# A change to a kernel

A Trainium2 kernel in raw Bass. Each change is traced through the code before it is run; then its result is given, and at the end why.

## The inputs

From the reference program:

~~~python
D_MODEL = 2048
BATCH = 1
SEQ = 256
DEPTH = 1
CHUNK = 64
EPS = 1e-6
SSM_EXPAND = 2
D_INNER = SSM_EXPAND * D_MODEL
SSM_HEAD_DIM = 64
SSM_HEADS = D_INNER // SSM_HEAD_DIM
SSM_GROUPS = 8
SSM_HPG = SSM_HEADS // SSM_GROUPS
SSM_STATE = 128
SSM_CONV = 4
CONV_DIM = D_INNER + 2 * SSM_GROUPS * SSM_STATE
ATTN_HEAD_DIM = 128
ATTN_Q_HEADS = 16
ATTN_KV_HEADS = 4
ATTN_QPK = ATTN_Q_HEADS // ATTN_KV_HEADS
ATTN_SCALE = ATTN_HEAD_DIM ** -0.5
IDX_HEADS = 16
IDX_HEAD_DIM = 64
IDX_SCALE = (IDX_HEAD_DIM ** -0.5) * (IDX_HEADS ** -0.5)
TOPK_MAX = 256
Q_BLOCK = 128
N_BRANCHES = 2
D_FF = 2 * D_MODEL
FFN_CONV = 3
IN_SPLITS = (D_INNER, CONV_DIM, SSM_HEADS,
             ATTN_Q_HEADS * ATTN_HEAD_DIM, ATTN_KV_HEADS * ATTN_HEAD_DIM, ATTN_KV_HEADS * ATTN_HEAD_DIM,
             IDX_HEADS * IDX_HEAD_DIM, IDX_HEAD_DIM, IDX_HEADS,
             N_BRANCHES * D_MODEL)
D_IN_PROJ = sum(IN_SPLITS)
kernel_name = "hybrid_ssd_dsa_gated_sandwich"
def setup_inputs(seed: int = 0) -> dict:
    key = jax.random.key(seed)
    ks = jax.random.split(key, 24)
    f32 = jnp.float32
    nrm = lambda k, shape, fan_in: jax.random.normal(k, shape, f32) * (fan_in ** -0.5)
    gain = lambda k: 1.0 + 0.02 * jax.random.normal(k, (DEPTH, D_MODEL), f32)
    dt0 = jnp.exp(jax.random.uniform(ks[9], (DEPTH, SSM_HEADS), f32) * (math.log(0.1) - math.log(0.001)) + math.log(0.001))
    dt_bias = dt0 + jnp.log(-jnp.expm1(-dt0))
    a_log = jnp.log(jax.random.uniform(ks[10], (DEPTH, SSM_HEADS), f32, 1.0, 16.0))
    return {
        "x": jax.random.normal(ks[0], (BATCH, SEQ, D_MODEL), f32),
        "norm_mix_pre": gain(ks[1]),
        "norm_mix_post": gain(ks[2]),
        "norm_ffn_pre": gain(ks[3]),
        "norm_ffn_post": gain(ks[4]),
        "w_in": nrm(ks[5], (DEPTH, D_MODEL, D_IN_PROJ), D_MODEL),
        "b_gate": 0.01 * jax.random.normal(ks[6], (DEPTH, N_BRANCHES * D_MODEL), f32),
        "conv_xbc_w": nrm(ks[7], (DEPTH, SSM_CONV, CONV_DIM), SSM_CONV),
        "conv_xbc_b": 0.01 * jax.random.normal(ks[8], (DEPTH, CONV_DIM), f32),
        "dt_bias": dt_bias,
        "a_log": a_log,
        "d_skip": 1.0 + 0.02 * jax.random.normal(ks[11], (DEPTH, SSM_HEADS), f32),
        "ssm_norm": 1.0 + 0.02 * jax.random.normal(ks[12], (DEPTH, D_INNER), f32),
        "w_ssm_out": nrm(ks[13], (DEPTH, D_INNER, D_MODEL), D_INNER),
        "w_attn_out": nrm(ks[14], (DEPTH, ATTN_Q_HEADS * ATTN_HEAD_DIM, D_MODEL), ATTN_Q_HEADS * ATTN_HEAD_DIM),
        "w_mix_out": nrm(ks[15], (DEPTH, D_MODEL, D_MODEL), D_MODEL),
        "w_up": nrm(ks[16], (DEPTH, D_MODEL, 2 * D_FF), D_MODEL),
        "conv_ffn_w": nrm(ks[17], (DEPTH, FFN_CONV, 2 * D_FF), FFN_CONV),
        "conv_ffn_b": 0.01 * jax.random.normal(ks[18], (DEPTH, 2 * D_FF), f32),
        "w_down": nrm(ks[19], (DEPTH, D_FF, D_MODEL), D_FF),
    }
def setup_inputs(seed=0):
    import zlib
    import numpy as np
    out = dict(_drawn_inputs(seed))
    spreads = {}
    factors = {'norm_mix_post': 3.354,
     'norm_ffn_pre': 3.55,
     'norm_ffn_post': 4.975,
     'b_gate': 8.0,
     'conv_xbc_b': 5.074,
     'd_skip': 5.215,
     'ssm_norm': 3.513,
     'conv_ffn_b': 7.095}
    for name, (base, spread) in spreads.items():
        noise = np.random.default_rng([zlib.crc32(name.encode()), seed]).standard_normal(out[name].shape)
        drawn = base * np.exp(spread * noise) if base else spread * noise
        out[name] = __import__('jax').numpy.asarray(drawn.astype(out[name].dtype))
    for name, factor in factors.items():
        out[name] = (out[name] * factor).astype(out[name].dtype)
    return out
~~~

## The kernel

This version passes the check below. Parts that the changes do not touch are left out, as marked.

~~~python
from contextlib import ExitStack
import concourse.bass as bass
from concourse import mybir
F32 = mybir.dt.float32
F32R = mybir.dt.float32r
# ... lines 6 to 11 stand in the diff
KT = D // P
D_INNER, D_FF = 4096, 4096
GROUPS, HPG, HEAD, STATE = 8, 8, 64, 128
HEADS = GROUPS * HPG
GX = D_INNER // GROUPS // P
# ... lines 17 to 20 left out
ATTN_SCALE = float(P) ** -0.5
IDX_SCALE = (64.0 ** -0.5) * (16.0 ** -0.5)
NONE = -1e30
TAKEN = -3e38
# ... lines 25 to 27 left out
C0 = B0 + GROUPS * STATE
DT0 = C0 + GROUPS * STATE
Q0 = DT0 + HEADS
K0 = Q0 + QH * P
V0 = K0 + KVH * P
QI0 = V0 + KVH * P
KI0 = QI0 + IDXH * 64
# ... lines 35 to 42 stand in the diff
PAR["skip"] = 5 * P
# ... lines 44 to 62 stand in the diff
    def link(self, ins):
        ins.then_inc(self.sem, 1)
        self.n += 1
        return self.n
    def linked(self, mark=None):
        self.eng.wait_ge(self.sem, (self.n if mark is None else mark) + self.shift)
    def enter(self, i, first, per):
        self.start, self.per, self.shift = self.n, per, (i - first) * per
# ... lines 71 to 73 left out
def build(nc, x, norm_mix_pre, norm_mix_post, norm_ffn_pre, norm_ffn_post, w_in, b_gate, conv_xbc_w,
# ... lines 75 to 77 left out
    with ctx:
        def sem(name):
            return ctx.enter_context(nc.semaphore(name))
        ARENA = 207 * 1024 + 512
        base = (nc.sbuf_base + 63) // 64 * 64
        ctx.enter_context(nc.sbuf_tensor("arena", [P, ARENA // 4], F32))
        K = 1024
        def place(name, shape, dt, at):
            size = 2 if dt == BF16 else 4
            for s in shape[1:]:
                size *= s
            at = (at + 31) // 32 * 32
            assert at + size <= ARENA, name
            return nc.alloc_sbuf_tensor_at(name, shape, dt, offset=base + at), at + size
        RH, RY, RO, RG = 0, 32 * K, 96 * K, 128 * K
        RR = 160 * K
        raw, at = place("raw", [P, 4, 4, 256], F32, RR)
        w_hi, at = place("w_hi", [P, 4, 2, 256], F32R, at)
        w_lo, at = place("w_lo", [P, 4, 2, 256], F32R, at)
        tmp, at = place("tmp", [P, 2, T], F32, at)
        par, at = place("par", [P, PAR_COLS], F32, at)
        ident, at = place("ident", [P, P], F32, at)
        ones, at = place("ones", [P, P], F32, at)
# ... lines 101 to 106 stand in the diff
        rstd, at = place("rstd", [P, T], F32, at)
# ... lines 108 to 128 stand in the diff
        cs, at = place("cs", [64, T], F32, at)
        cs_split, at = place("cs_split", [64, 2, T], F32R, at)
        assert at <= RY + 64 * K
        small, at = place("small", [64, 4], F32, RY + 20 * K)
        v_t, at = place("v_t", [P, 2, T], F32, at)
        q_idx, at = place("q_idx", [P, 2, 2, T], F32, at)
        rel, at = place("rel", [P, 2, 3 * P], F32, at)
        assert at <= RY + 32 * K
        k_t, at = place("k_t", [P, KVH, T], F32, RG)
        v_tok, at = place("v_tok", [P, KVH, T], F32, at)
        sel, at = place("sel", [16, HPG, P], F32R, at)
        cs_g, at = place("cs_g", [16, GROUPS, T], F32R, at)
        dw_tok, at = place("dw_tok", [P, 2, P], F32, at)
        ncs_tok, at = place("ncs_tok", [P, 2, HEADS], F32, at)
        score, at = place("score", [P, 3 * P], F32, at)
        best, at = place("best", [P, 2, 8], F32, at)
        lg, at = place("lg", [P, 3 * P], F32, at)
        prob, at = place("prob", [P, 3 * P], F32, at)
        prob_t, at = place("prob_t", [P, 3 * P], F32, at)
        stats, at = place("stats", [P, 8], F32, at)
        q_st, at = place("q_st", [P, 2, T], F32, at)
        k_st, at = place("k_st", [P, T], F32, at)
        v_st, at = place("v_st", [P, T], F32, at)
        dt_st, at = place("dt_st", [P, 2, HPG], F32, at)
        ncs_st, at = place("ncs_st", [P, 2, HPG], F32, at)
        assert at <= RG + 32 * K, at - RG
        xc, at = place("xc", [P, GX, T], F32, RY)
        bc, at = place("bc", [P, 2, T], F32, at)
        zs, at = place("zs", [P, GX, T], F32, at)
        yx, at = place("yx", [P, GX, T], F32, at)
        xdt, at = place("xdt", [P, 2, 4 * P], F32, at)
        cb, at = place("cb", [P, 3 * P], F32, at)
        dec, at = place("dec", [P, 2, 3 * P], F32, at)
        mt, at = place("mt", [P, 2, 3 * P], F32, at)
        upad, at = place("upad", [P, 2, T + 4], F32, at)
        cc, at = place("cc", [P, 2, T], F32, at)
        th, at = place("th", [P, 2, T], F32, at)
        assert at <= RY + 32 * K, at - RY
        fpad, at = place("fpad", [P, 2, 2, T + 4], F32, RH)
        fcc, at = place("fcc", [P, 2, T], F32, at)
        fg, at = place("fg", [P, T], F32, at)
        fa, at = place("fa", [P, T], F32, at)
        bank = [ctx.enter_context(nc.psum_tensor(f"bank{b}", [P, 512], F32)) for b in range(8)]
        misc, sums, y_ps = bank[5], bank[6], bank[7]
        raw_in = [sem(f"raw_in{s}") for s in range(4)]
        hi_done, lo_done, half_used = sem("hi_done"), sem("lo_done"), sem("half_used")
        main_out, tile_out = sem("main_out"), sem("tile_out")
        misc_ready, misc_read = sem("misc_ready"), sem("misc_read")
        x_in = [sem("x_in0"), sem("x_in1")]
        par_in, small_in, skip_in, cs_in, x_again_in = (sem(n) for n in (
            "par_in", "small_in", "skip_in", "cs_in", "x_again_in"))
        consts, skip_rows, par_mm, par_out, par_half = (sem(n) for n in (
            "consts", "skip_rows", "par_mm", "par_out", "par_half"))
        x_sq, x_rms, x_norm, xt_mm, h_out, h_split = (sem(n) for n in (
            "x_sq", "x_rms", "x_norm", "xt_mm", "h_out", "h_split"))
        dt_step, scored, mask_set = sem("dt_step"), sem("scored"), sem("mask_set")
        staged_attn, staged_ssd = sem("staged_attn"), sem("staged_ssd")
        lg_done, exp_done, prob_done, o_hi = sem("lg_done"), sem("exp_done"), sem("prob_done"), sem("o_hi")
        tap_first, taps, tanhs, silus = sem("tap_first"), sem("taps"), sem("tanhs"), sem("silus")
        sums_ready, dec_done, mt_done, y_mm, y_out = (sem(n) for n in (
            "sums_ready", "dec_done", "mt_done", "y_mm", "y_out"))
        gated, sq_done, sq_added, rms_done, rstd_done = (sem(n) for n in (
# ... lines 191 to 201 stand in the diff
            return par[:, at:at + 1] if isinstance(at, int) else par[:, bass.ds(at, 1)]
        def tile_of(tensor, n):
            if isinstance(n, int):
                return tensor[:, n, :]
            return tensor[:, bass.ds(n, 1), :].rearrange("p a t -> p (a t)")
        def rows_of(a):
            return a.rearrange("a (t p) -> (a t) p" if len(a.shape) == 2 else "a k (t p) -> (a k t) p", p=P)
        out_rows = out.rearrange("a (s p) d -> p (a s) d", p=P)
# ... lines 210 to 212 left out
        def _(sp):
            for s in range(2):
                sp.dma_start(x_rows[:, s, :], x_view[:, s, :]).then_inc(x_in[s], 16)
# ... lines 216 to 220 left out
            wmix = w_mix_out.rearrange("a (t p) c -> p (a t) c", p=P)
            wdown = w_down.rearrange("a (t p) c -> p (a t) c", p=P)
            def slot_free(u):
                sp.wait_ge(lo_done, 2 * u - 6)
            def plain(w, m, c, u, s):
                slot_free(u)
                for k in (1, 0):
                    sp.dma_start(raw[:, s, 2 * k:2 * k + 2, :],
                                 w[:, 4 * m + 2 * k:4 * m + 2 * k + 2, bass.ds(c, 256)]).then_inc(raw_in[s], 16)
            def two(w, m, g, u, s):
                slot_free(u)
# ... lines 232 to 237 stand in the diff
                sp.dma_start(raw[:, :, :, 64 * n:64 * n + 64].rearrange("p s t c -> p (s t) c"),
                             win[:, :, c:c + 64]).then_inc(raw_in[n], 16)
            u = 4
            for c in ([V0, V0 + 256] + [QI0 + 256 * p for p in range(4)] + [K0, K0 + 256]):
                for m in range(4):
                    plain(win, m, c, u + m, m)
# ... lines 244 to 255 left out
            with sp.Fori(0, 16) as i:
                for m in range(4):
                    plain(win, m, i * 256 + GATE0, i * 4 + (u + m), m)
            u = HALF["O"] // 2
            with sp.Fori(0, 8) as i:
                for m in range(8):
                    plain(wssm, m, i * 256, i * 12 + (u + m), m % 4)
# ... lines 263 to 284 stand in the diff
            links = Links(pool, pool_link)
            link, linked = links.link, links.linked
            sel_f, _ = place("sel_f", [16, HPG, P], F32, RO)
            pool.memset(ident[:], 0.0)
            pool.memset(ones[:], 1.0)
# ... lines 290 to 317 left out
            def stage_ssd(i):
# ... lines 319 to 323 left out
                src = tile_of(cs_g, i)
                pool.tensor_copy(cs_st[:], src.bitcast(F32)).then_inc(staged_ssd, 1)
            pool.wait_ge(tile_out, 20)
# ... lines 327 to 329 left out
            with pool.Fori(1, GROUPS) as i:
                pool.wait_ge(misc_ready, i * MISC_S + (MISC_Q - MISC_S + 7))
# ... lines 332 to 334 left out
            with pool.Fori(0, GROUPS) as i:
                for n in range(3):
                    pool.wait_ge(sq_done, i * 4 + (n + 2))
                    if n:
# ... lines 339 to 368 stand in the diff
                r0, n = PAR[name], src.shape[0]
                for b in range(r0 // P, (r0 + n - 1) // P + 1):
                    lo, hi = max(r0, b * P), min(r0 + n, b * P + P)
                    act.dma_start(par_rows[lo - b * P:hi - b * P, b, :], src[lo - r0:hi - r0, :]).then_inc(par_in, 16)
                    loads += 1
            assert loads == PAR_LOADS, loads
# ... lines 375 to 377 left out
            def split(i, per, c):
                slot, m = (c // 2) % 4, c % 2
                if m == 0:
                    act.wait_ge(raw_in[slot], i * (LOADS * 2 * per) + 16 * (LOADS * (c // 8 + 1) + FIRST_LOADS - LOADS))
                if not isinstance(i, int) or i * per + c >= 4:
                    act.wait_ge(half_used, i * per + (c - 3))
                act.activation(w_hi[:, c % 4, :, :], raw[:, slot, 2 * m:2 * m + 2, :], ACT.Copy).then_inc(hi_done, 1)
            def main_copy(i, halves, tiles, h, n, b):
                act.wait_ge(half_used, i * halves + (h + 1))
                if not isinstance(i, int) or i * tiles + n >= 2:
                    act.wait_ge(tile_out, i * tiles + (n - 1))
                act.activation(tmp[:, n % 2, :], bank[b][:, 0:T], ACT.Copy).then_inc(main_out, 1)
# ... lines 390 to 456 left out
                    act.activation(cc[:, t, :], upad[:, t, 3:3 + T], ACT.Identity, scale=col("xbc_w", tile[t] + 3 * 48),
                                   bias=col("xbc_b", tile[t])).then_inc(tap_first, 1)
# ... lines 459 to 513 left out
            with act.Fori(0, GROUPS) as i:
                for j in range(16):
# ... lines 516 to 522 left out
                    if j == 7:
                        act.wait_ge(misc_ready, i + (MISC_G + 1))
                        act.activation(rms[:], misc[:, 0:T], ACT.Sqrt, scale=1.0 / 512,
                                       bias=eps[:, 0:1]).then_inc(misc_read, 1)
                    if 10 <= j < 14:
                        act.wait_ge(yn_done, i * 4 + (j - 9))
                        dst = y_s[:, bass.ds(i * 4 + (j - 10), 1), 0:T].rearrange("p a t -> p (a t)")
# ... lines 530 to 535 left out
            def merged_hi(i):
                for t in range(2):
                    act.wait_ge(yn_done, i * 2 + (33 + t))
                    dst = h_s[:, 2 * i + t, 0:T] if isinstance(i, int) else (
                        h_s[:, bass.ds(i * 2 + t, 1), 0:T].rearrange("p a t -> p (a t)"))
                    act.activation(dst, yn[:, t, :], ACT.Copy, scale=0.5).then_inc(yn_hi, 1)
            def branch_turn(i, before):
                for j in range(24):
# ... lines 544 to 546 left out
                    if j in (2, 4, 6, 8):
                        g = i * 2 + ((j - 2) // 4 * 16 + (j - 2) // 2 % 2)
                        act.activation(tile_of(gate, g), tile_of(gate, g), ACT.Tanh, scale=0.5,
                                       bias=col("gate_b", g)).then_inc(gate_tanh, 1)
                    if j in (15, 23):
                        for t in range(2):
                            n = 2 * (j // 16) + t
                            main_copy(i, 24, 4, H + j, N + n, n)
            branch_turn(0, None)
            with act.Fori(1, 8) as i:
# ... lines 557 to 597 stand in the diff
                    act.wait_ge(tile_out, f * 2 + (N + t + 1))
                    act.activation(fcc[:, t, :], fpad[:, k, t, 2:2 + T], ACT.Identity,
                                   scale=col("ffn_w", f + (2 * 64 + 32 * t)), bias=col("ffn_b", f + 32 * t)).then_inc(f_first, 1)
# ... lines 601 to 603 left out
            def ffn_hi(f):
                act.wait_ge(f_act, f + 1)
                dst = y_s[:, f, 0:T] if isinstance(f, int) else y_s[:, bass.ds(f, 1), 0:T].rearrange("p a t -> p (a t)")
                act.activation(dst, fa[:], ACT.Copy).then_inc(f_hi, 1)
            def ffn_turn(i, peeled):
                for k in range(2):
                    f = i * 2 + (k - 1)
                    for j in range(8):
                        split(i, 16, H + 8 * k + j + LEAD)
                        if not (peeled and k == 0):
                            if j == 0:
                                ffn_first(f, 1 - k)
                            if j == 2:
                                ffn_gelu(f)
                            if j == 4:
                                ffn_hi(f)
                    for t in range(2):
                        main_copy(i, 16, 4, H + 8 * k + 7, N + 2 * k + t, 2 * k + t)
            ffn_turn(0, True)
            with act.Fori(1, 16) as i:
                ffn_turn(i, False)
            ffn_first(31, 1)
            ffn_gelu(31)
            ffn_hi(31)
# ... lines 628 to 651 stand in the diff
            link, linked = links.link, links.linked
            def lo(i, per, c):
                dve.wait_ge(hi_done, i * per + (c + 1))
                dve.tensor_tensor(w_lo[:, c % 4, :, :], raw[:, (c // 2) % 4, 2 * (c % 2):2 * (c % 2) + 2, :],
                                  w_hi[:, c % 4, :, :].bitcast(F32), ALU.subtract).then_inc(lo_done, 1)
            def evac(i, per, n, b, dst):
                dve.wait_ge(main_out, i * per + (n + 1))
                dve.tensor_tensor(dst, bank[b][:, T:2 * T], tmp[:, n % 2, :], ALU.add).then_inc(tile_out, 1)
# ... lines 660 to 663 left out
            for s in range(2):
                dve.tensor_scalar(diag[:, s, :], ident[:], eps[:, 6 + s:7 + s], None, ALU.mult).then_inc(x_norm, 1)
# ... lines 666 to 674 left out
            marks = []
# ... lines 676 to 794 left out
            def conv_taps(i, k, tile):
                mark = [0, 0]
                for n in (2, 1, 0):
                    for t in range(2):
# ... lines 799 to 802 left out
                        ins = dve.scalar_tensor_tensor(out=cc[:, t, :], in0=upad[:, t, n:n + T],
                                                       scalar=col("xbc_w", tile[t] + n * 48), in1=cc[:, t, :],
# ... lines 805 to 893 left out
            def scaled(dst_t, src, scale_col):
                dve.scalar_tensor_tensor(out=yn[:, dst_t, :], in0=src, scalar=scale_col, in1=rstd[:],
                                         op0=ALU.mult, op1=ALU.mult).then_inc(yn_done, 1)
# ... lines 897 to 907 left out
                        scaled((j + 1) % 2, tile_of(y_raw, i * 4 + (j - 9)), col("ssm_norm", i * 4 + (j - 9)))
# ... lines 909 to 958 left out
            with dve.Fori(1, 8) as i:
                links.enter(i, 1, 4)
                branch_turn(i, i - 1)
            links.leave(7)
            gated_branch(7, 1)
# ... lines 964 to 1003 stand in the diff
                mark = [0, 0]
                for n in (1, 0):
                    for t in range(2):
                        if n:
                            dve.wait_ge(f_first, f * 2 + (t + 1))
                        else:
                            linked(mark[t])
                        ins = dve.scalar_tensor_tensor(out=fcc[:, t, :], in0=fpad[:, k, t, n:n + T],
# ... lines 1012 to 1017 left out
            def ffn_product(f):
                dve.wait_ge(f_gelu, f + 1)
                dve.wait_ge(f_taps, f * 2 + 2)
                dve.tensor_tensor(fa[:], fg[:], fcc[:, 1, :], ALU.mult).then_inc(f_act, 1)
            def ffn_lo(f):
                part = (lambda c: y_s[:, f, c:c + T]) if isinstance(f, int) else (
                    lambda c: y_s[:, bass.ds(f, 1), c:c + T].rearrange("p a t -> p (a t)"))
                dve.wait_ge(f_hi, f + 1)
                dve.tensor_tensor(part(T), fa[:], part(0).bitcast(F32), ALU.subtract).then_inc(act_split, 1)
            def ffn_turn(i, peeled):
                for k in range(2):
                    f = i * 2 + (k - 1)
                    for j in range(8):
                        lo(i, 16, H + 8 * k + j + LEAD)
                        if not (peeled and k == 0):
                            if j == 1:
                                ffn_conv(f, 1 - k)
                            if j == 3:
                                ffn_product(f)
                            if j == 5:
                                ffn_lo(f)
                    for t in range(2):
                        evac(i, 4, N + 2 * k + t, 2 * k + t, fpad[:, k, t, 2:2 + T])
            ffn_turn(0, True)
            with dve.Fori(1, 16) as i:
                links.enter(i, 1, 4)
                ffn_turn(i, False)
            links.leave(15)
            ffn_conv(31, 1)
            ffn_product(31)
            ffn_lo(31)
# ... lines 1049 to 1075 stand in the diff
                pe.wait_ge(lo_done, i * per + (c + 1))
                for k in range(2):
                    for t, b in enumerate((b0, b1)):
                        w = (c % 4, k, slice(P * t, P * t + P))
                        pe.matmul(bank[b][:], w_hi[:, w[0], w[1], w[2]], src[:, k0 + k, :],
# ... lines 1081 to 1086 stand in the diff
            def h_bank(b):
                for k in range(2):
                    for s in range(2):
                        kt = 2 * b + k
                        last = mm(bank[b][:, T * k + P * s:T * k + P * s + P], x_rows[:, s, P * kt:P * kt + P],
                                  diag[:, s, :])
                last.then_inc(xt_mm, 1)
            pe.wait_ge(consts, 1)
            pe.wait_ge(par_in, 16 * PAR_LOADS)
            for b in range(4):
                last = pe.transpose(bank[6][:, P * b:P * b + P], par_rows[:, b, :], ident[:])
            last.then_inc(par_mm, 1)
# ... lines 1099 to 1229 left out
            with pe.Fori(0, GROUPS) as i:
                for k in range(2):
                    pe.wait_ge(tile_out, i * 4 + (N + 2 * k - 2))
                    for j in range(8):
                        half(i, 16, H + 8 * k + j, h_s, 2 * j, 2 * k, 2 * k + 1, j == 0)
                        if k == 0 and j == 6:
                            pe.wait_ge(sq_added, i * 3 + 3)
                            pe.wait_ge(misc_read, i + MISC_G)
                            mm(misc[:, 0:T], ones[:], sq_sum[:]).then_inc(misc_ready, 1)
            H, N = HALF["O"], TILE["O"]
            pe.wait_ge(y_split, 32)
            with pe.Fori(0, 8) as i:
                pe.wait_ge(tile_out, i * 4 + (N - 2))
                for j in range(16):
                    half(i, 24, H + j, y_s, 2 * j, 0, 1, j == 0)
                pe.wait_ge(tile_out, i * 4 + N)
                for j in range(8):
# ... lines 1247 to 1305 stand in the diff
def kernel(**inputs):
    import numpy as np
    import concourse.bacc as bacc
    from concourse.bass_utils import run_bass_kernel_spmd
    nc = bacc.Bacc("TRN2", target_bir_lowering=False, num_devices=1)
    arrays, args = {}, []
    for name in _INS:
        a = np.ascontiguousarray(inputs[name])
        arrays[f"in_{name}"] = a
        args.append(nc.dram_tensor(f"in_{name}", a.shape, mybir.dt.from_np(a.dtype), kind="ExternalInput").ap())
    args.append(nc.dram_tensor("out", (1, T, D), F32, kind="ExternalOutput").ap())
# ... lines 1317 to 1319 left out
~~~

## The check

Each version is built for the chip and then run in the instruction-level simulator with its race detector on. The run must end, and the outputs must be finite and agree with the reference within bounds. A version can fail by a data race, a semaphore race, a deadlock, NaN or inf, wrong values, a read of memory that it has not written, or a refusal by the build. The simulator fills memory that was never written with NaN and refuses most reads of bytes that still belong to an earlier tile.

## Change 1, to the kernel above

~~~diff
--- before.py
+++ after.py
@@ -6,6 +6,7 @@
 BF16 = mybir.dt.bfloat16
 ALU = mybir.AluOpType
 ACT = mybir.ActivationFunctionType
+AXIS = mybir.AxisListType
 P = 128
 T = 256
 D = 2048
@@ -35,8 +36,8 @@
 GATE0 = KI0 + 64 + IDXH
 PAR = {}
 _at = 0
-for _name, _n in (("mix_pre", 16), ("mix_post", 16), ("ffn_pre", 16), ("ffn_post", 16), ("gate_b", 32),
-                  ("xbc_b", 48), ("ssm_norm", 32), ("ffn_b", 64), ("xbc_w", 192), ("ffn_w", 192)):
+for _name, _n in (("mix_pre", 16), ("ffn_pre", 16), ("gate_b", 32), ("xbc_b", 48), ("ssm_norm", 32),
+                  ("ffn_b", 64), ("xbc_w", 192), ("ffn_w", 192)):
     PAR[_name] = _at
     _at += _n
 PAR_ROWS = _at
@@ -44,19 +45,19 @@
 PAR_COLS = 5 * P + 32
 HALF, TILE = {}, {}
 _h = _t = 0
-for _name, _pairs, _halves in (("Q", 17, 8), ("S", 40, 8), ("G", 16, 8), ("O", 16, 12), ("M", 8, 8),
-                               ("U", 32, 8), ("D", 8, 16)):
+for _name, _halves, _tiles in (("Q", 136, 34), ("S", 320, 80), ("G", 128, 32), ("O", 192, 32), ("M", 64, 8),
+                               ("U", 256, 64), ("D", 128, 8)):
     HALF[_name], TILE[_name] = _h, _t
-    _h += _pairs * _halves
-    _t += 2 * _pairs
+    _h += _halves
+    _t += _tiles
 HALVES = _h
 LEAD = 3
 FIRST_LOADS, LOADS = 1, 2
 MISC_Q = 3 + IDXH
 MISC_S = 9
 MISC_G = MISC_Q + GROUPS * MISC_S
-MISC_M = MISC_G + GROUPS
-PAR_LOADS = 14
+PAR_LOADS = 12
+WIDE = 512
 class Links:
     def __init__(self, eng, sem):
         self.eng, self.sem, self.n, self.shift, self.per = eng, sem, 0, 0, 0
@@ -101,6 +102,7 @@
         ident_b, at = place("ident_b", [P, P], BF16, at)
         tri_b, at = place("tri_b", [P, P], BF16, at)
         eps, at = place("eps", [P, 8], F32, at)
+        stat, at = place("stat", [P, 3, 16], F32, at)
         sq, at = place("sq", [P, 2, T], F32, at)
         sq_sum, at = place("sq_sum", [P, T], F32, at)
         rms, at = place("rms", [P, T], F32, at)
@@ -108,21 +110,25 @@
         cs_st, at = place("cs_st", [16, T], F32R, at)
         yn, at = place("yn", [P, 2, T], F32, at)
         h_s, _ = place("h_s", [P, KT, 2 * T], F32R, RH)
-        dn, _ = place("dn", [P, KT, T], F32, RH)
         y_s, _ = place("y_s", [P, 32, 2 * T], F32R, RY)
         y_raw, _ = place("y_raw", [P, 32, T], F32, RY + 32 * K)
         o_s, _ = place("o_s", [P, KT, 2 * T], F32R, RO)
         q_t, _ = place("q_t", [P, KT, T], F32, RO + 16 * K)
         out_t, _ = place("out_t", [P, 2, D], F32, RO)
         gate, _ = place("gate", [P, 32, T], F32, RG)
-        mo, _ = place("mo", [P, KT, T], F32, RG)
-        x2_t, _ = place("x2_t", [P, KT, T], F32, RG + 16 * K)
+        gained, _ = place("gained", [P, 2, D], F32, RG)
+        x2, _ = place("x2", [P, 2, D], F32, RG + 16 * K)
         h_t, at = place("h_t", [P, KT, T], F32, RY)
         par_rows, at = place("par_rows", [P, 6, P], F32, at)
         skip2, at = place("skip2", [32, 2], F32, at)
         diag, _ = place("diag", [P, 2, P], F32, RY + 30 * K)
         x_rows, at = place("x_rows", [P, 2, D], F32, RY + 32 * K)
-        x_again, _ = place("x_again", [P, 2, D], F32, RY)
+        x_again, at = place("x_again", [P, 2, D], F32, RY)
+        mix_gain, at = place("mix_gain", [P, D], F32, at)
+        mix_junk, at = place("mix_junk", [P, WIDE], F32, at)
+        diag2, _ = place("diag2", [P, 2, P], F32, at)
+        ffn_gain, at = place("ffn_gain", [P, D], F32, RH + 16 * K)
+        ffn_junk, _ = place("ffn_junk", [P, WIDE], F32, at)
         k_idx, at = place("k_idx", [P, T], F32, RY + 48 * K)
         dt_w, at = place("dt_w", [P, T], F32, at)
         dtv, at = place("dtv", [64, 9, T], F32, at)
@@ -191,11 +197,12 @@
             "gated", "sq_done", "sq_added", "rms_done", "rstd_done"))
         yn_done, yn_hi, y_split, gate_tanh, m_split = (sem(n) for n in (
             "yn_done", "yn_hi", "y_split", "gate_tanh", "m_split"))
-        xt2_mm, xt2_out, x2_done, h2_split = (sem(n) for n in ("xt2_mm", "xt2_out", "x2_done", "h2_split"))
+        gain_in = [sem("gain_in0"), sem("gain_in1")]
+        summed, rooted, inverted, x2_done, x2_sq = (sem(n) for n in ("summed", "rooted", "inverted", "x2_done", "x2_sq"))
+        diag2_done, h2_mm, h2_hi, h2_split = (sem(n) for n in ("diag2_done", "h2_mm", "h2_hi", "h2_split"))
         f_first, f_taps, f_gelu, f_act, f_hi, act_split = (sem(n) for n in (
             "f_first", "f_taps", "f_gelu", "f_act", "f_hi", "act_split"))
-        res_done, out_mm, out_copied, out_sent = (sem(n) for n in (
-            "res_done", "out_mm", "out_copied", "out_sent"))
+        out_done, out_sent = sem("out_done"), sem("out_sent")
         act_link, dve_link, pool_link = sem("act_link"), sem("dve_link"), sem("pool_link")
         def col(name, n):
             at = PAR[name] + n
@@ -232,6 +239,12 @@
                 for k in range(2):
                     src = w[:, 4 * m:4 * m + 4, k, bass.ds(g, 1), :].rearrange("p t g c -> p t (g c)")
                     sp.dma_start(raw[:, s, :, P * k:P * k + P], src).then_inc(raw_in[s], 16)
+            def wide(w, m, c, u, s):
+                slot_free(u)
+                for k in range(2):
+                    sp.dma_start(raw[:, s, 2 * k:2 * k + 2, :].rearrange("p a c -> p (a c)"),
+                                 w[:, 2 * m + k:2 * m + k + 1, bass.ds(c, WIDE)].rearrange("p a c -> p (a c)")).then_inc(
+                                     raw_in[s], 16)
             for s in range(2):
                 sp.wait_ge(x_in[s], 16)
             for n, c in enumerate((KI0, KI0, DT0, KI0 + 64)):
@@ -263,22 +276,22 @@
                 for m in range(4):
                     plain(wattn, m, i * 256, i * 12 + (u + 8 + m), m)
             u = HALF["M"] // 2
-            with sp.Fori(0, 8) as i:
-                for m in range(4):
-                    plain(wmix, m, i * 256, i * 4 + (u + m), m)
+            with sp.Fori(0, 4) as i:
+                for m in range(8):
+                    wide(wmix, m, i * WIDE, i * 8 + (u + m), m % 4)
             u = HALF["U"] // 2
             with sp.Fori(0, 32) as i:
                 for m in range(4):
                     two(wup, m, i, i * 4 + (u + m), m)
             u = HALF["D"] // 2
-            with sp.Fori(0, 8) as i:
-                for m in range(8):
-                    plain(wdown, m, i * 256, i * 8 + (u + m), m % 4)
+            with sp.Fori(0, 4) as i:
+                for m in range(16):
+                    wide(wdown, m, i * WIDE, i * 16 + (u + m), m % 4)
             for n in range(8):
-                s, q = n % 2, n // 2
-                sp.wait_ge(out_copied, n + 1)
-                sp.dma_start(out_rows[:, s, 512 * q:512 * q + 512],
-                             out_t[:, s, 512 * q:512 * q + 512]).then_inc(out_sent, 16)
+                t, q = n // 4, n % 4
+                sp.wait_ge(out_done, n + 1)
+                sp.dma_start(out_rows[:, t, WIDE * q:WIDE * q + WIDE],
+                             out_t[:, t, WIDE * q:WIDE * q + WIDE]).then_inc(out_sent, 16)
             sp.wait_ge(out_sent, 8 * 16)
         @block.gpsimd
         def _(pool):
@@ -339,30 +352,18 @@
                         pool.wait_ge(sq_added, i * 3 + n)
                     pool.tensor_tensor(sq_sum[:], sq[:, 0, :] if n == 0 else sq_sum[:], sq[:, (n + 1) % 2, :],
                                        ALU.add).then_inc(sq_added, 1)
-            def sum_squares(done, added, turns):
-                link(pool.memset(sq_sum[:], 0.0))
-                linked()
-                with pool.Fori(0, turns) as i:
-                    for n in range(2):
-                        pool.wait_ge(sq_done, i * 2 + (done + n + 1))
-                        pool.wait_ge(sq_added, i * 2 + (added + n))
-                        pool.tensor_tensor(sq_sum[:], sq_sum[:], sq[:, n, :], ALU.add).then_inc(sq_added, 1)
             pool.wait_ge(half_used, HALF["M"])
             for s in range(2):
                 pool.dma_start(x_again[:, s, :], x_view[:, s, :]).then_inc(x_again_in, 16)
-            pool.wait_ge(misc_ready, MISC_M)
-            sum_squares(32, 24, 8)
-            pool.wait_ge(misc_ready, MISC_M + 1)
-            sum_squares(48, 40, 8)
-            pool.wait_ge(misc_ready, MISC_M + 2)
-            sum_squares(64, 56, 8)
+            pool.dma_start(mix_gain[:], norm_mix_post.rearrange("a d -> (a d)").partition_broadcast(P)).then_inc(gain_in[0], 16)
+            pool.wait_ge(half_used, HALF["U"])
+            pool.dma_start(ffn_gain[:], norm_ffn_post.rearrange("a d -> (a d)").partition_broadcast(P)).then_inc(gain_in[1], 16)
         @block.scalar
         def _(act):
             links = Links(act, act_link)
             link, linked = links.link, links.linked
-            rows = {"mix_pre": norm_mix_pre, "mix_post": norm_mix_post, "ffn_pre": norm_ffn_pre,
-                    "ffn_post": norm_ffn_post, "gate_b": b_gate, "xbc_b": conv_xbc_b, "ssm_norm": ssm_norm,
-                    "ffn_b": conv_ffn_b, "xbc_w": conv_xbc_w, "ffn_w": conv_ffn_w}
+            rows = {"mix_pre": norm_mix_pre, "ffn_pre": norm_ffn_pre, "gate_b": b_gate, "xbc_b": conv_xbc_b,
+                    "ssm_norm": ssm_norm, "ffn_b": conv_ffn_b, "xbc_w": conv_xbc_w, "ffn_w": conv_ffn_w}
             loads = 0
             for name, a in rows.items():
                 src = rows_of(a)
@@ -557,41 +558,38 @@
                 branch_turn(i, i - 1)
             merged_hi(7)
             H, N = HALF["M"], TILE["M"]
-            def mix_turn(i):
-                for j in range(16):
-                    split(i, 16, H + j + LEAD)
-                    if j % 8 == 7:
-                        k = j // 8
-                        for t in range(2):
-                            main_copy(i, 16, 4, H + j, N + 2 * k + t, 2 * k + t)
-                        for t in range(2):
-                            n = 2 * k + t
-                            act.wait_ge(tile_out, i * 4 + (N + n + 1))
-                            act.wait_ge(sq_added, i * 4 + (24 + n - 1))
-                            act.activation(sq[:, t, :], tile_of(mo, i * 4 + n), ACT.Square).then_inc(sq_done, 1)
-            def x_out(g):
-                for b in range(4):
-                    act.wait_ge(xt2_mm, 4 * g + b + 1)
-                    kt = 8 * g + 2 * b
-                    act.activation(x2_t[:, kt:kt + 2, :].rearrange("p a t -> p (a t)"), bank[4 + b][:],
-                                   ACT.Copy).then_inc(xt2_out, 1)
-            for turns, g in (((0, 2), 0), ((2, 3), 1), ((3, 4), None)):
-                with act.Fori(*turns) as i:
-                    mix_turn(i)
-                if g is not None:
-                    x_out(g)
-            def rms_of(use, scale):
-                act.wait_ge(misc_ready, use + 1)
-                act.activation(rms[:], misc[:, 0:T], ACT.Sqrt, scale=scale, bias=eps[:, 0:1]).then_inc(misc_read, 1)
-            rms_of(MISC_M, 1.0 / D)
+            def wide_sq(i, per, h, n, k, use, junk):
+                act.wait_ge(half_used, i * per + (h + 1))
+                for t in range(2):
+                    q = i * 4 + (2 * k + t)
+                    act.wait_ge(main_out, i * 4 + (n + 2 * k + t))
+                    dst = stat[:, use, q:q + 1] if isinstance(q, int) else stat[:, use, bass.ds(q, 1)]
+                    act.activation(junk[:], bank[2 * k + t][:], ACT.Square, accum_out=dst).then_inc(main_out, 1)
+            def root(use):
+                act.wait_ge(summed, use + 1)
+                act.activation(stat[:, use, 10:12], stat[:, use, 8:10], ACT.Sqrt, scale=1.0 / D,
+                               bias=eps[:, 0:1]).then_inc(rooted, 1)
+            def load_root():
+                act.activation(eps[:, 4:6], eps[:, 2:4], ACT.Sqrt)
+            load_root()
+            with act.Fori(0, 2) as i:
+                for k in range(2):
+                    for j in range(16):
+                        split(i, 32, H + 16 * k + j + LEAD)
+                    wide_sq(i, 32, H + 16 * k + 15, N, k, 0, mix_junk)
+            root(0)
+            for n in range(8):
+                t, q = n // 4, n % 4
+                act.wait_ge(x2_done, n + 1)
+                if n:
+                    act.wait_ge(x2_sq, n)
+                act.activation(mix_junk[:], x2[:, t, WIDE * q:WIDE * q + WIDE], ACT.Square,
+                               accum_out=stat[:, 1, 2 * q + t:2 * q + t + 1]).then_inc(x2_sq, 1)
+            root(1)
             for kt in range(KT):
-                act.wait_ge(x2_done, kt + 1)
-                act.wait_ge(sq_added, 40 + kt - 1)
-                act.activation(sq[:, kt % 2, :], x2_t[:, kt, :], ACT.Square).then_inc(sq_done, 1)
-            rms_of(MISC_M + 1, 1.0 / D)
-            for kt in range(KT):
-                act.wait_ge(yn_done, 48 + kt + 1)
-                act.activation(o_s[:, kt, 0:T], yn[:, kt % 2, :], ACT.Copy).then_inc(yn_hi, 1)
+                act.wait_ge(h2_mm, kt + 1)
+                act.activation(o_s[:, kt, 0:T], bank[4 + kt % 4][:, 0:T], ACT.Copy,
+                               scale=col("ffn_pre", kt)).then_inc(h2_hi, 1)
             H, N = HALF["U"], TILE["U"]
             def ffn_first(f, k):
                 for t in range(2):
@@ -628,24 +626,15 @@
             H, N = HALF["D"], TILE["D"]
             def down_turn(i, last):
                 for k in range(2):
-                    for j in range(16):
-                        if not last or 16 * k + j + LEAD < 32:
-                            split(i, 32, H + 16 * k + j + LEAD)
-                    for t in range(2):
-                        main_copy(i, 32, 4, H + 16 * k + 15, N + 2 * k + t, 2 * k + t)
-                    for t in range(2):
-                        n = 2 * k + t
-                        act.wait_ge(tile_out, i * 4 + (N + n + 1))
-                        act.wait_ge(sq_added, i * 4 + (56 + n - 1))
-                        act.activation(sq[:, t, :], tile_of(dn, i * 4 + n), ACT.Square).then_inc(sq_done, 1)
-            with act.Fori(0, 3) as i:
+                    for j in range(32):
+                        if not last or 32 * k + j + LEAD < 64:
+                            split(i, 64, H + 32 * k + j + LEAD)
+                    wide_sq(i, 64, H + 32 * k + 31, N, k, 2, ffn_junk)
+            load_root()
+            with act.Fori(0, 1) as i:
                 down_turn(i, False)
-            down_turn(3, True)
-            rms_of(MISC_M + 2, 1.0 / D)
-            for n in range(8):
-                s, q = n % 2, n // 2
-                act.wait_ge(out_mm, q + 1)
-                act.activation(out_t[:, s, 512 * q:512 * q + 512], bank[4 * s + q][:], ACT.Copy).then_inc(out_copied, 1)
+            down_turn(1, True)
+            root(2)
         @block.vector
         def _(dve):
             links = Links(dve, dve_link)
@@ -964,40 +953,41 @@
             merge(7)
             merged_lo(7)
             H, N = HALF["M"], TILE["M"]
-            with dve.Fori(0, 4) as i:
-                for j in range(16):
-                    lo(i, 16, H + j + LEAD)
-                    if j % 8 == 7:
-                        for t in range(2):
-                            k = j // 8
-                            evac(i, 4, N + 2 * k + t, 2 * k + t, tile_of(mo, i * 4 + (2 * k + t)))
-            dve.wait_ge(misc_read, MISC_M + 1)
-            link(dve.reciprocal(rstd[:], rms[:]))
-            linked()
-            marks = []
-            for kt in range(KT + 1):
-                if kt < KT:
-                    marks.append(link(dve.scalar_tensor_tensor(out=mo[:, kt, :], in0=mo[:, kt, :],
-                                                               scalar=col("mix_post", kt), in1=rstd[:],
-                                                               op0=ALU.mult, op1=ALU.mult)))
-                if kt:
-                    linked(marks[kt - 1])
-                    if kt == 1:
-                        dve.wait_ge(xt2_out, 8)
-                    dve.tensor_tensor(x2_t[:, kt - 1, :], x2_t[:, kt - 1, :], mo[:, kt - 1, :],
-                                      ALU.add).then_inc(x2_done, 1)
-            dve.wait_ge(misc_read, MISC_M + 2)
-            link(dve.reciprocal(rstd[:], rms[:]))
-            linked()
-            for kt in range(KT + 1):
-                if kt < KT:
-                    if kt >= 2:
-                        dve.wait_ge(h2_split, kt - 1)
-                    scaled(kt % 2, x2_t[:, kt, :], col("ffn_pre", kt))
-                if kt:
-                    dve.wait_ge(yn_hi, 48 + kt)
-                    dve.tensor_tensor(o_s[:, kt - 1, T:2 * T], yn[:, (kt - 1) % 2, :], o_s[:, kt - 1, 0:T].bitcast(F32),
-                                      ALU.subtract).then_inc(h2_split, 1)
+            def wide_gain(i, per, n, b, gain, k):
+                for t in range(2):
+                    dve.wait_ge(main_out, i * per + (n + t + 1))
+                    at = i * (2 * WIDE) + WIDE * k
+                    dve.tensor_tensor(gained[:, t, bass.ds(at, WIDE)], bank[b + t][:], gain[:, bass.ds(at, WIDE)],
+                                      ALU.mult).then_inc(tile_out, 1)
+            def inverse(use, squares):
+                squares()
+                dve.tensor_reduce(stat[:, use, 8:10], stat[:, use, 0:8].rearrange("p (n t) -> p t n", t=2), AXIS.X,
+                                  ALU.add).then_inc(summed, 1)
+                dve.wait_ge(rooted, use + 1)
+                dve.reciprocal(stat[:, use, 12:14], stat[:, use, 10:12]).then_inc(inverted, 1)
+                dve.wait_ge(inverted, use + 1)
+            with dve.Fori(0, 2) as i:
+                for k in range(2):
+                    for j in range(16):
+                        lo(i, 32, H + 16 * k + j + LEAD)
+                    if k == 0:
+                        dve.wait_ge(gain_in[0], 16)
+                    wide_gain(i, 4, N + 2 * k, 2 * k, mix_gain, k)
+            inverse(0, lambda: dve.wait_ge(main_out, N + 8))
+            dve.wait_ge(x_again_in, 32)
+            dve.wait_ge(tile_out, N + 8)
+            for n in range(8):
+                t, q = n // 4, n % 4
+                at = slice(WIDE * q, WIDE * q + WIDE)
+                dve.scalar_tensor_tensor(out=x2[:, t, at], in0=gained[:, t, at], scalar=stat[:, 0, 12 + t:13 + t],
+                                         in1=x_again[:, t, at], op0=ALU.mult, op1=ALU.add).then_inc(x2_done, 1)
+            inverse(1, lambda: dve.wait_ge(x2_sq, 8))
+            for t in range(2):
+                dve.tensor_scalar(diag2[:, t, :], ident[:], stat[:, 1, 12 + t:13 + t], None, ALU.mult).then_inc(diag2_done, 1)
+            for kt in range(KT):
+                dve.wait_ge(h2_hi, kt + 1)
+                dve.scalar_tensor_tensor(out=o_s[:, kt, T:2 * T], in0=bank[4 + kt % 4][:, 0:T], scalar=col("ffn_pre", kt),
+                                         in1=o_s[:, kt, 0:T].bitcast(F32), op0=ALU.mult, op1=ALU.subtract).then_inc(h2_split, 1)
             link(dve.memset(fpad[:, :, :, 0:2], 0.0))
             H, N = HALF["U"], TILE["U"]
             def ffn_conv(f, k):
@@ -1049,27 +1039,21 @@
             H, N = HALF["D"], TILE["D"]
             def down_turn(i, last):
                 for k in range(2):
-                    for j in range(16):
-                        if not last or 16 * k + j + LEAD < 32:
-                            lo(i, 32, H + 16 * k + j + LEAD)
-                    for t in range(2):
-                        evac(i, 4, N + 2 * k + t, 2 * k + t, tile_of(dn, i * 4 + (2 * k + t)))
-            with dve.Fori(0, 3) as i:
+                    for j in range(32):
+                        if not last or 32 * k + j + LEAD < 64:
+                            lo(i, 64, H + 32 * k + j + LEAD)
+                    wide_gain(i, 4, N + 2 * k, 2 * k, ffn_gain, k)
+            dve.wait_ge(gain_in[1], 16)
+            with dve.Fori(0, 1) as i:
                 down_turn(i, False)
-            down_turn(3, True)
-            dve.wait_ge(misc_read, MISC_M + 3)
-            link(dve.reciprocal(rstd[:], rms[:]))
-            linked()
-            marks = []
-            for kt in range(KT + 1):
-                if kt < KT:
-                    marks.append(link(dve.scalar_tensor_tensor(out=dn[:, kt, :], in0=dn[:, kt, :],
-                                                               scalar=col("ffn_post", kt), in1=rstd[:],
-                                                               op0=ALU.mult, op1=ALU.mult)))
-                if kt:
-                    linked(marks[kt - 1])
-                    dve.tensor_tensor(x2_t[:, kt - 1, :], x2_t[:, kt - 1, :], dn[:, kt - 1, :],
-                                      ALU.add).then_inc(res_done, 1)
+            down_turn(1, True)
+            inverse(2, lambda: dve.wait_ge(main_out, N + 8))
+            dve.wait_ge(tile_out, N + 8)
+            for n in range(8):
+                t, q = n // 4, n % 4
+                at = slice(WIDE * q, WIDE * q + WIDE)
+                dve.scalar_tensor_tensor(out=out_t[:, t, at], in0=gained[:, t, at], scalar=stat[:, 2, 12 + t:13 + t],
+                                         in1=x2[:, t, at], op0=ALU.mult, op1=ALU.add).then_inc(out_done, 1)
         @block.tensor
         def _(pe):
             def half(i, per, c, src, k0, b0, b1, start):
@@ -1081,6 +1065,15 @@
                                   start=start and k == 0, stop=False, skip_group_check=True)
                         last = pe.matmul(bank[b][:, T:2 * T], w_lo[:, w[0], w[1], w[2]], src[:, k0 + k, 0:T],
                                          start=False, stop=True, skip_group_check=True)
+                last.then_inc(half_used, 1)
+            def wide_half(i, per, c, src, kt, b):
+                pe.wait_ge(lo_done, i * per + (c + 1))
+                hi = w_hi[:, c % 4, :, :].rearrange("p k c -> p (k c)")
+                low = w_lo[:, c % 4, :, :].rearrange("p k c -> p (k c)")
+                for t in range(2):
+                    for w, at in ((hi, 0), (low, 0), (hi, T)):
+                        last = pe.matmul(bank[b + t][:], src[:, kt, at + P * t:at + P * t + P], w,
+                                         start=kt == 0 and w is hi and at == 0, stop=True, skip_group_check=True)
                 last.then_inc(half_used, 1)
             def mm(o, a, b, start=True):
                 return pe.matmul(o, a, b, start=start, stop=True, skip_group_check=True)
@@ -1247,59 +1240,42 @@
                     half(i, 24, H + 16 + j, o_s, 2 * j, 2, 3, j == 0)
             H, N = HALF["M"], TILE["M"]
             pe.wait_ge(m_split, KT)
-            def mix_turn(i):
+            with pe.Fori(0, 2) as i:
+                for k in range(2):
+                    pe.wait_ge(tile_out, i * 4 + (N + 2 * k - 2))
+                    for j in range(16):
+                        wide_half(i, 32, H + 16 * k + j, h_s, j, 2 * k)
+            def h2_bank(kt):
+                if kt >= 4:
+                    pe.wait_ge(h2_split, kt - 3)
+                for t in range(2):
+                    last = mm(bank[4 + kt % 4][:, P * t:P * t + P], x2[:, t, P * kt:P * kt + P], diag2[:, t, :])
+                last.then_inc(h2_mm, 1)
+            pe.wait_ge(diag2_done, 2)
+            for kt in range(4):
+                h2_bank(kt)
+            H, N = HALF["U"], TILE["U"]
+            def up_turn(i, first):
                 for k in range(2):
                     pe.wait_ge(tile_out, i * 4 + (N + 2 * k - 2))
                     for j in range(8):
-                        half(i, 16, H + 8 * k + j, h_s, 2 * j, 2 * k, 2 * k + 1, j == 0)
-            def x_again_t(g):
-                for b in range(4):
-                    if g:
-                        pe.wait_ge(xt2_out, b + 1)
-                    for k in range(2):
-                        for s in range(2):
-                            kt = 8 * g + 2 * b + k
-                            last = pe.transpose(bank[4 + b][:, T * k + P * s:T * k + P * s + P],
-                                                x_again[:, s, P * kt:P * kt + P], ident[:])
-                    last.then_inc(xt2_mm, 1)
-            def total(use):
-                pe.wait_ge(misc_read, use)
-                mm(misc[:, 0:T], ones[:], sq_sum[:]).then_inc(misc_ready, 1)
-            for turns, g in (((0, 2), 0), ((2, 3), 1), ((3, 4), None)):
-                with pe.Fori(*turns) as i:
-                    mix_turn(i)
-                if g is not None:
-                    pe.wait_ge(x_again_in, 32)
-                    x_again_t(g)
-            pe.wait_ge(xt2_out, 8)
-            pe.wait_ge(sq_added, 40)
-            total(MISC_M)
-            pe.wait_ge(sq_added, 56)
-            total(MISC_M + 1)
-            H, N = HALF["U"], TILE["U"]
-            with pe.Fori(0, 16) as i:
+                        if first and k == 0:
+                            pe.wait_ge(h2_split, 2 * j + 2)
+                        half(i, 16, H + 8 * k + j, o_s, 2 * j, 2 * k, 2 * k + 1, j == 0)
+                        if first and k == 0 and j < 6:
+                            for kt in (2 * j + 4, 2 * j + 5):
+                                h2_bank(kt)
+            up_turn(0, True)
+            with pe.Fori(1, 16) as i:
+                up_turn(i, False)
+            H, N = HALF["D"], TILE["D"]
+            with pe.Fori(0, 2) as i:
                 for k in range(2):
                     pe.wait_ge(tile_out, i * 4 + (N + 2 * k - 2))
-                    for j in range(8):
-                        pe.wait_ge(h2_split, 2 * j + 2)
-                        half(i, 16, H + 8 * k + j, o_s, 2 * j, 2 * k, 2 * k + 1, j == 0)
-            H, N = HALF["D"], TILE["D"]
-            with pe.Fori(0, 4) as i:
-                for k in range(2):
-                    pe.wait_ge(tile_out, i * 4 + (N + 2 * k - 2))
-                    for j in range(16):
-                        pe.wait_ge(act_split, 2 * j + 2)
-                        half(i, 32, H + 16 * k + j, y_s, 2 * j, 2 * k, 2 * k + 1, j == 0)
-            pe.wait_ge(sq_added, 72)
-            total(MISC_M + 2)
-            pe.wait_ge(misc_read, MISC_M + 3)
-            for kt in range(KT):
-                pe.wait_ge(res_done, kt + 1)
-                for s in range(2):
-                    last = pe.transpose(bank[4 * s + kt // 4][:, P * (kt % 4):P * (kt % 4) + P],
-                                        x2_t[:, kt, P * s:P * s + P], ident[:])
-                if kt % 4 == 3:
-                    last.then_inc(out_mm, 1)
+                    for j in range(32):
+                        if j % 2 == 0:
+                            pe.wait_ge(act_split, j + 2)
+                        wide_half(i, 64, H + 32 * k + j, y_s, j, 2 * k)
 _INS = ["x", "norm_mix_pre", "norm_mix_post", "norm_ffn_pre", "norm_ffn_post", "w_in", "b_gate", "conv_xbc_w",
         "conv_xbc_b", "dt_bias", "a_log", "d_skip", "ssm_norm", "w_ssm_out", "w_attn_out", "w_mix_out", "w_up",
         "conv_ffn_w", "conv_ffn_b", "w_down"]
~~~

### Trace

**Step 1. The diff in order.**
- Header: `AXIS` is added. `PAR` loses `mix_post` and `ffn_post`. Tile counts become M=8, D=8. `MISC_M` goes, `PAR_LOADS = 12`, `WIDE = 512`.
- SBUF: `stat` [P,3,16] is added. `dn`, `mo`, `x2_t` go. `gained`, `x2`, `mix_gain`, `mix_junk`, `diag2`, `ffn_gain`, `ffn_junk` come.
- Semaphores: `gain_in`, `summed`, `rooted`, `inverted`, `x2_sq`, `diag2_done`, `h2_mm`, `h2_hi`, `out_done` replace the `xt2_*`, `res_done`, `out_mm`, `out_copied` set.
- SP: `wide` loads 512-column rows for M and D, and the stores wait on `out_done`.
- Pool: `sum_squares` goes and two broadcast gain loads come.
- ScalarE: `wide_sq`, `root`, `load_root`, and a 16-trip `h2_hi` loop.
- VectorE: `wide_gain`, `inverse`, the `x2` and `diag2` computation, and an `h2_split` loop.
- PE: `wide_half` on banks 0 to 3, `h2_bank` on banks 4 to 7, and a peeled `up_turn(0, True)`.

**Step 2. Space.** From `RR` = 163840: raw 16384, w_hi and w_lo 8192 each, tmp 2048, par 2688, ident and ones 512 each, ident_b and tri_b 256 each, eps 32, stat 192, sq 2048, sq_sum, rms, rstd and cs_st 1024 each, yn 2048. The end is 211296. `ARENA` is 212480, so 1184 bytes remain.

**Step 3. Parameter rows.** The offsets are mix_pre 0, ffn_pre 16, gate_b 32, xbc_b 64, ssm_norm 112, ffn_b 144, xbc_w 208, ffn_w 400, end 592. Loads by 128-row block are 1+1+1+1+2+1+3+2 = 12, which equals `PAR_LOADS`. The handling of the partial block 4 stands in lines left out.

**Step 4. Half and tile numbers.** HALF is S=136, G=456, O=584, M=776, U=840, D=1096. TILE is M=178, U=186, D=250. Wide M uses 4 column blocks by 8 `m` by 2 halves = 64. Wide D uses 4 by 16 by 2 = 128. Both match. 776/2, 840/2 and 1096/2 are all multiples of 4, so slot `m % 4` agrees with `(c // 2) % 4`.

**Step 5. Is `wide_half` arithmetically right?** The stationary operand is `src[:, kt, at + P*t ...]`, features by tokens. The moving operand is 512 weight columns. The result is tokens by 512 columns, one full bank. `start` is true only for kt 0 with hi at 0, so the other two products accumulate in that bank. The products are hi·hi, lo weight·hi, and hi weight·lo. One 512-wide fp32 output is the bank limit that the Trainium skill's PSUM page gives, so it is legal.

**Step 6. Can ScalarE and VectorE collide on a bank in M?** `wide_sq` waits `half_used` ≥ 792 for the first block, squares bank 0, and raises `main_out` to 179. `wide_gain` waits 179 before it reads bank 0. ScalarE is then on bank 1. At i=1, k=0 PE waits `tile_out` ≥ 4+178-2 = 180, so banks 0 and 1 have been read by both. At i=1, k=1 it waits 182, which covers banks 2 and 3. No overlap.

**Step 7. Overlays.** `mix_gain`, `mix_junk` and `diag2` lie at RY+16K to RY+27K, in y_s tiles 8 to 13. The gain load waits `half_used` ≥ 776, and PE has finished y_s by then. `ffn_gain` at RH+16K waits 840, after the last h_s read, and `fa` ends near RH+8.3K. `gained` and `x2` cover the old gate, and M matmuls come only after `m_split`.

**Step 8. Statistics.** Column q = 2·block+t, and the reduce view `"p (n t) -> p t n"` sums four blocks for each t. The chain `summed`, `rooted`, `inverted` orders each use, and `wait_ge(inverted, use + 1)` covers the same-engine scalar read. `load_root` reads `eps[:, 2:4]`, whose writer stands in left-out lines.

**Step 9. How far do the splits reach when M ends?** In ScalarE's M loop the last call is i=1, k=1, j=15: c = 776+16+15+3 = 810 with `i * per` = 32, so half 842. `hi_done` ends at 843. VectorE's `lo` uses the same numbers, so `lo_done` ends at 843. These are U halves 840, 841 and 842, that is LEAD = 3.

**Step 10. Who makes half 843 next?** On ScalarE the next split is the first one of `ffn_turn(0, True)`: `split(i, 16, H + 8 * k + j + LEAD)` = 843. Before it comes the whole loop `for kt in range(KT): act.wait_ge(h2_mm, kt + 1)`, 16 trips with no split inside. VectorE is alike: all 16 `h2_hi` waits come before its `lo` of 843. The question is whether PE can reach `h2_mm` = 16 with only three halves of weights.

**Step 11. PE's walk.** After `diag2_done` ≥ 2, kt 0 to 3 are issued and `h2_mm` reaches 4. In `up_turn(0, True)`, k=0:
- j=0: waits `h2_split` ≥ 2, half 840 needs `lo_done` ≥ 841, present. Then kt 4 and 5, `h2_mm` 6.
- j=1: `h2_split` ≥ 4, half 841 needs 842, present. kt 6 and 7, `h2_mm` 8.
- j=2: `h2_split` ≥ 6, half 842 needs 843, present. kt 8 and 9; kt 9 waits `h2_split` ≥ 6. `h2_mm` 10.
- j=3: `h2_split` ≥ 8 is reachable. Half 843 executes `pe.wait_ge(lo_done, i * per + (c + 1))` = 844. The value is 843.

kt 10 and 11 stand after this half in the text, so PE cannot issue them first.

**Step 12. Closing the circle.** ScalarE completes kt 0 to 9 and waits `h2_mm` ≥ 11. VectorE completes ten and waits `h2_hi` ≥ 11. PE waits `lo_done` ≥ 844, which needs VectorE's `lo` of half 843, after `hi_done` from ScalarE. Could another engine raise these? `lo_done` is raised only in `lo`, `hi_done` only in `split`, and `h2_mm` only in `h2_bank` among the printed lines. SP is held by `slot_free` and Pool waits on nothing that frees them. Each queue is walked in order, so no schedule avoids it.

**Step 13. The remaining places.** D: two turns of 64 halves, and `32 * k + j + LEAD < 64` stops the last one rightly. `out_t` at RO overwrites o_s after U. The SP store order matches `t, q = n // 4, n % 4`. Bank reuse in `h2_bank` is covered by `h2_split` ≥ kt-3. None of these fails before U.

**Step 14. Weighing.** The unseen writer of `eps[:, 2:4]` and the builder's view of the new forms are only possible faults. The three-way wait in the first up turn is certain on every schedule, because three prepared halves permit `h2_mm` to reach only 10 while 16 are demanded before any fourth half is split. The forecast is a hang early in the U phase.

Verdict before the run: it deadlocks (chance of passing: 3 in 100).

### Result

The version deadlocked.

~~~text
DeadlockException: Deadlock detected!
simulate(): machine quiescent with 56 timeline(s) still parked — deadlock:
  core 0 I-10035: parked on SemWait { wait: SyncWait { sync_type: semaphore, id: 105, ant_name: Some("lo_done"), wait_mode: sem_ge_reg, wait_value: None, wait_reg: Some("SP_tmp_1097") }, receive_overhead_ns: 0 }
  core 0 I-3319: parked on SemWait { wait: SyncWait { sync_type: semaphore, id: 165, ant_name: Some("h2_mm"), wait_mode: sem_ge_imm, wait_value: Some(11), wait_reg: None }, receive_overhead_ns: 8 }
  core 0 I-5870: parked on SemWait { wait: SyncWait { sync_type: semaphore, id: 166, ant_name: Some("h2_hi"), wait_mode: sem_ge_imm, wait_value: Some(11), wait_reg: None }, receive_overhead_ns: 7 }
[cut]
~~~

## Trying a fix

Steps 11 and 12 found it: the two waits for 11 are ScalarE on `h2_mm` and VectorE on `h2_hi`; the `lo_done` wait, its value in a register, is likely PE's for 844. The repair tried here lets `h2_bank` finish without half 843: PE issues all sixteen first.

~~~diff
--- before.py
+++ after.py
@@ -1253,5 +1253,5 @@
                 last.then_inc(h2_mm, 1)
             pe.wait_ge(diag2_done, 2)
-            for kt in range(4):
+            for kt in range(KT):
                 h2_bank(kt)
             H, N = HALF["U"], TILE["U"]
@@ -1263,7 +1263,4 @@
                             pe.wait_ge(h2_split, 2 * j + 2)
                         half(i, 16, H + 8 * k + j, o_s, 2 * j, 2 * k, 2 * k + 1, j == 0)
-                        if first and k == 0 and j < 6:
-                            for kt in (2 * j + 4, 2 * j + 5):
-                                h2_bank(kt)
             up_turn(0, True)
             with pe.Fori(1, 16) as i:
~~~

Sixteen `h2_bank` calls need only `diag2_done` and `h2_split`, which ScalarE and VectorE supply inside their own loops, so both loops end and half 843 is split. Banks 4 to 7 are still guarded by `h2_split` ≥ kt-3, and every semaphore total is unchanged. The remaining risk is a fault in U or D, or wrong values, which the deadlock hid; the printed counts there agree. Chance of passing: 84 in 100.

The patched version passed the check.

The pass confirms that the wait ring is gone; the patched version was not run on a chip. It cures the fault with more order than needed: half 840 needs `h2_split` 2, yet PE now issues all sixteen `h2_bank` calls first, so the interleaving in `up_turn` is lost. Keeping it would take splitting halves 843, 844 and 845 within the `h2_hi` and `h2_split` loops, 843 before the wait of kt 10, 844 before that of kt 12 and 845 before that of kt 14; half 843 alone would only move the ring to half 844. The try's "likely PE's for 844" is false: `SP_tmp_1097` belongs to SP, in `slot_free`. PE's wait for 844 is not among the printed lines; in `up_turn(0, True)` its value is a constant.

## Why change 1 failed

The deciding rule comes from the code: a wait ring cannot be satisfied on any schedule. Before the change, the `h2_split` loop went through `yn_hi` between VectorE and ScalarE and needed no matmul issued after a U half, so PE's wait for a half closed no ring. The Trainium skill's hang page names unsatisfiable semaphore waits as a usual cause of hangs, so a chip would hang too (not run).

The trace in hindsight. The forecast was right, and steps 9 to 12 decided it. The message also bears out step 12's "SP is held by `slot_free`".

Step 7 is false in one number: "`fa` ends near RH+8.3K". The sizes are 4160 + 2048 + 1024 + 1024 = 8256 bytes, which is 8.06K with K = 1024. The overlay conclusion stands.

Step 3 rested on left-out lines for block 4, and step 8 for the writer of `eps[:, 2:4]`. The deadlock does not settle these, but the patched version passed the check, and the patch alters neither.

To carry over. When a change interleaves one engine's matmul groups with weight halves prepared a fixed LEAD ahead, walk that engine until the lead runs out and check that no preparing engine holds the next half back behind a wait for a group that the walked engine issues only after that half.
